# A change to a kernel

A Trainium2 kernel in raw Bass. Each change is traced through the code before it is run; then its result is given, and at the end why.

## The inputs

From the reference program:

~~~python
D_MODEL = 1024
BATCH = 1
SEQ = 512
DEPTH = 1
DEC_BATCH = 8
DEC_SEQ = 4
PAST_LEN = 4096
PAGE_SIZE = 128
S5_WIDTH = D_MODEL // 2
S5_GROUP = 16
S5_GROUPS = S5_WIDTH // S5_GROUP
S5_STATE = 64
MLA_HEADS = 8
QK_NOPE = 64
QK_ROPE = 32
V_DIM = 64
Q_LORA = 384
KV_LORA = 256
ROPE_BASE = 10000.0
Q_BLOCK = 128
D_FF = 2816
NORM_EPS = 1e-6
IN_WIDTH = S5_WIDTH + Q_LORA + KV_LORA + QK_ROPE + 2 * D_MODEL
SPLITS = (S5_WIDTH, S5_WIDTH + Q_LORA, S5_WIDTH + Q_LORA + KV_LORA,
          S5_WIDTH + Q_LORA + KV_LORA + QK_ROPE, S5_WIDTH + Q_LORA + KV_LORA + QK_ROPE + D_MODEL)
kernel_name = "hybrid_s5_mla_macaron_step"
~~~

The reference program's inputs, by name, type and shape:

~~~text
x_prompt: float32 [1, 512, 1024]
x_sample: float32 [8, 4, 1024]
cache_latent: float32 [1, 320, 128, 256]
cache_k_rope: float32 [1, 320, 128, 32]
state_ssm_re: float32 [1, 8, 32, 64]
state_ssm_im: float32 [1, 8, 32, 64]
page_table: int32 [8, 32]
g_ffn1: float32 [1, 1024]
w_ffn1_gate: float32 [1, 1024, 2816]
w_ffn1_up: float32 [1, 1024, 2816]
w_ffn1_down: float32 [1, 2816, 1024]
g_mix: float32 [1, 1024]
w_in: float32 [1, 1024, 3232]
s5_a_re: float32 [1, 32, 64]
s5_a_im: float32 [1, 32, 64]
s5_log_dt: float32 [1, 32]
s5_b_re: float32 [1, 32, 64, 16]
s5_b_im: float32 [1, 32, 64, 16]
s5_c_re: float32 [1, 32, 16, 64]
s5_c_im: float32 [1, 32, 16, 64]
s5_d: float32 [1, 32, 16]
w_glu: float32 [1, 512, 512]
b_glu: float32 [1, 512]
w_a_out: float32 [1, 512, 1024]
g_q: float32 [1, 384]
w_uq: float32 [1, 384, 8, 96]
g_kv: float32 [1, 256]
w_uk: float32 [1, 256, 8, 64]
w_uv: float32 [1, 256, 8, 64]
w_b_out: float32 [1, 512, 1024]
w_out: float32 [1, 1024, 1024]
g_ffn2: float32 [1, 1024]
w_ffn2_gate: float32 [1, 1024, 2816]
w_ffn2_up: float32 [1, 1024, 2816]
w_ffn2_down: float32 [1, 2816, 1024]
g_final: float32 [1024]
~~~

## The kernel

This version passes the check below. Parts that the changes do not touch are left out, as marked.

~~~python
import math
import numpy as np
import concourse.bass as bass
from concourse import mybir
FP = mybir.dt.float32
FR = mybir.dt.float32r
U32 = mybir.dt.uint32
I32 = mybir.dt.int32
ALU = mybir.AluOpType
ACT = mybir.ActivationFunctionType
AX = mybir.AxisListType
P = 128
D_MODEL, SEQ, DEC_BATCH, DEC_SEQ = 1024, 512, 8, 4
NEW = DEC_BATCH * DEC_SEQ
TOK = SEQ + NEW
HALF = TOK // 2
KC = D_MODEL // P
# ... lines 18 to 20 left out
UC = S5_WIDTH // P
ST = S5_GROUPS * S5_STATE // P
SEG = 128
NSEG = SEQ // SEG
H, NOPE, ROPE, VD = 8, 64, 32, 64
Q_LORA, KV_LORA = 384, 256
QC, LC = Q_LORA // P, KV_LORA // P
# ... lines 28 to 33 left out
UPB = N_PAGES // UNIT
# ... lines 35 to 43 left out
def build(nc, a):
# ... lines 45 to 81 left out
    s5p = new("s5p", [24, ST])
# ... lines 83 to 86 left out
    stat = new("stat", [5, DEC_BATCH * (UPB + 1)])
# ... lines 88 to 112 left out
    RX, RH, RT, RF = 2 * KC * T4, 2 * max(BLOCKS) * T4, 8 * T4, 229344 - rf
    q = inside("q", [H, TOK], FP, rx, 0, RX)
    u = inside("u", [UC, TOK], FP, rh, 0, RH)
    ckv = inside("ckv", [LC, TOK], FP, rh, 4 * T4, RH)
# ... lines 117 to 122 left out
    w_uv = inside("w_uv", [LC, H * VD], FP, rh, 16 * T4 + 12800, RH)
# ... lines 124 to 128 left out
    rq = inside("rq", [TOK], FP, rt, 6 * T4, RT)
# ... lines 130 to 144 left out
    o_t = inside("o_t", [UC, TOK], FP, rt, 4 * T4, RT)
# ... lines 146 to 163 left out
    z_hi = inside("z_hi", [UC, TOK], FR, s5_at, 4 * T4, S5_SIZE)
# ... lines 165 to 173 left out
    olat = inside("olat", [LC, H, NEW], FP, s5_at, 8 * T4 + 5120, S5_SIZE)
# ... lines 175 to 181 left out
    m_hi = inside("m_hi", [KC, TOK], FR, rh, 0, RH)
    m_lo = at("m_lo", [KC, TOK], FR, s5_at)
# ... lines 184 to 194 left out
    (ARE, AIM, LDT, DT, MAG, TH, NTURN, SINT, SHALF, COST, ABR, ABI, DEN, KRE, KIM, TA, TB, NR, C7, NS7, S7) = range(21)
    GU = [2 * n for n in BLOCKS]
    S_MIX = 2 * D_FF // P + 2 * KC
    S_Q = S_MIX + 10
    S_GLU = S_Q + H // 2
# ... lines 200 to 205 left out
    T_GLU = T_Q + H
    T_V = T_GLU + UC
    T_H = T_V + 4
    T_B = T_H + 3 * H
    T_OUT = T_B + 2 * KC
# ... lines 211 to 227 left out
    N_FFN1, N_MIX, N_KV, N_Q, N_FFN2, N_FIN = range(6)
# ... lines 229 to 255 left out
    S = type("Sems", (), sem)
# ... lines 257 to 259 left out
    def _(sp):
# ... lines 261 to 296 left out
        sp.wait_ge(S.tile_done, S_MIX)
# ... lines 298 to 313 left out
        sp.wait_ge(S.tile_done, T_Q)
        load(bw[:, :, :, :], a["b_w"], S.b_in)
        unit(0)
        sp.wait_ge(S.tile_done, T_GLU)
        load(newmask[0:HT, :], a["newmask"], S.mask_in)
        load(n_h0[:, :, :, :], a["h0"], S.h0_in)
        sp.wait_ge(S.evac, T_GLU)
        sp.wait_ge(S.q_done, H)
        for v in range(1, DEC_BATCH * UPB):
            unit(v)
            if v == 3:
                sp.wait_ge(S.kvn_done, LC)
# ... lines 326 to 329 left out
        sp.wait_ge(S.rot_done, ST)
# ... lines 331 to 345 left out
    def _(act):
# ... lines 347 to 351 left out
        def split_hi(s, tiles, i=0, n=None):
# ... lines 353 to 356 left out
            if tiles is not None:
                act.wait_ge(S.tile_done, tiles)
            nc.scalar.copy(w_hi[:, s % 2, 0:n, :], raw[:, s % NRAW, 0:n, :]).then_inc(S.hi_done, 1)
        def split_next(s):
            split_hi(s, last_tile(s - 2) + 1)
# ... lines 362 to 371 left out
        def ffn(s0, t0, f0, norm, g_next, norm_next):
            s, t, f = s0, t0, f0
            for b, nb in enumerate(BLOCKS):
                def gate_up(i, last=False):
                    for r in range(4):
# ... lines 377 to 381 left out
                        if r % 2 == 0:
                            act.wait_ge(S.evac, t + r + 1 + 4 * i)
                            nc.scalar.activation(silu[:, j, :], gate[:, j, :], ACT.Silu).then_inc(S.silu_done, 1)
                        else:
                            act.wait_ge(S.hid_done, f + j + 1 + 2 * i)
                            nc.scalar.copy(hid_hi[:, 2 * i + j, :], hid[:, j, :]).then_inc(S.hidh_done, 1)
# ... lines 388 to 391 left out
                gate_up(nb // 2 - 1, last=True)
# ... lines 393 to 395 left out
                for m in range(KC):
                    split_hi(s + m + 2, t + m + 1)
                    if b == 1:
                        act.wait_ge(S.evac, t + m + 1)
# ... lines 400 to 407 left out
        def s5_parameters():
            act.wait_ge(S.s5_in, 48)
            nc.scalar.activation(s5p[:, DT, :], s5p[:, LDT, :], ACT.Exp).then_inc(S.s5_act, 1)
            act.wait_ge(S.s5_dve, 1)
            nc.scalar.activation(s5p[:, MAG, :], s5p[:, TA, :], ACT.Exp).then_inc(S.s5_act, 1)
            act.wait_ge(S.s5_dve, 2)
            nc.scalar.activation(s5p[:, SINT, :], s5p[:, TH, :], ACT.Sin)
            nc.scalar.activation(s5p[:, SHALF, :], s5p[:, TH, :], ACT.Sin, scale=0.5).then_inc(S.s5_act, 1)
# ... lines 416 to 427 left out
        for i in range(10):
            split_hi(t + i + 2, t + i + 1)
            if i == 0:
                root(N_MIX, 0, D_MODEL)
            if i == 3:
                act.wait_ge(S.evac, t + 3)
                for k in range(LC):
# ... lines 435 to 448 stand in the diff
        act.wait_ge(S.new_nm, 1)
        nc.scalar.activation(p_new[0:HT, :], s_new[0:HT, :], ACT.Exp).then_inc(S.new_exp, 1)
        def unit_exp(v):
            c = column(v)
# ... lines 453 to 455 left out
            nc.scalar.activation(p_n[:, v % 2, :], e[:, v % 2, 0:UJ * PAGE], ACT.Exp, bias=stat[:, 0, c:c + 1],
                                 accum_out=stat[:, 1, c:c + 1]).then_inc(S.un_exp, 1)
            nc.scalar.activation(stat[:, 3, c:c + 1], stat[:, 2, c:c + 1], ACT.Exp)
        unit_exp(0)
        for v in range(DEC_BATCH * UPB):
            act.wait_ge(S.un_t, v + 1)
            if v >= 2:
                act.wait_ge(S.un_pv, v - 1)
# ... lines 464 to 481 stand in the diff
        for i in range(UC):
            for k in (2 * i, 2 * i + 1):
                nc.scalar.activation(xb_hi[:, k, :], h[:, k, :], ACT.Copy, scale=gains[:, G_MIX + k:G_MIX + k + 1]).then_inc(S.xhi_done, 1)
            if i % 2 == 1:
                split_next(S_GLU + i // 2 + 2)
            act.wait_ge(S.evac, T_GLU + i + 1)
# ... lines 488 to 490 left out
        glu_product(UC - 1)
        def turned(n):
# ... lines 493 to 496 left out
            nc.scalar.copy(pt_p[:, n % 2, 0:w], e[:, 2, 0:w]).then_inc(S.pt_done, 1)
        def gates(t, count):
            for x in range(2):
                act.wait_ge(S.evac, t + x + 1)
                nc.scalar.activation(gate_m[:, x, :], gate_m[:, x, :], ACT.Tanh, scale=0.5).then_inc(S.gate_done, 1)
        for n in range(4 * H):
# ... lines 503 to 507 left out
            nc.scalar.activation(p_p[:, n % 2, 0:w], e[:, n % 2, 0:w], ACT.Exp, bias=stat[:, 0, n:n + 1],
                                 accum_out=stat[:, 1, n:n + 1]).then_inc(S.exp_done, 1)
            if n >= 1:
                turned(n - 1)
            if hd % 2 == 0 and i == 2:
                split_next(S_A + 3 * hd // 2 + 2)
            if hd % 2 == 1 and i == 0:
                gates(branch_tile(hd - 1), hd)
                split_next(S_A + 3 * (hd // 2) + 3)
            if hd % 2 == 0 and hd > 0 and i == 0:
                split_next(S_A + 3 * hd // 2 + 1)
        turned(4 * H - 1)
        split_next(S_B + 1)
        act.wait_ge(S.o_done, H)
        for c in range(UC):
            nc.scalar.copy(o_hi[:, c, :], o_t[:, c, :]).then_inc(S.oh_done, 1)
        act.wait_ge(S.kept, 32)
        def merged_hi(m):
            act.wait_ge(S.merged_done, m + 1)
            nc.scalar.activation(m_hi[:, m, :], merged[:, m % 2, :], ACT.Copy, scale=0.5).then_inc(S.mh_done, 1)
        for i in range(KC // 2):
            s, t = S_B + 3 * i, T_B + 4 * i
            split_next(s + 2)
            gates(t, None)
            split_next(s + 3)
# ... lines 533 to 538 left out
        for m in range(KC):
            split_hi(S_OUT + m + 2, T_OUT + m + 1)
            act.wait_ge(S.evac, T_OUT + m + 1)
# ... lines 542 to 546 left out
    def _(pool):
# ... lines 548 to 559 left out
        def ffn(t0, f0, norm_next):
            t, f = t0, f0
            for b, nb in enumerate(BLOCKS):
                with pool.Fori(0, nb // 2) as i:
                    for j in range(2):
                        pool.wait_ge(S.silu_done, f + j + 1 + 2 * i)
                        pool.wait_ge(S.evac, t + 2 * j + 2 + 4 * i)
# ... lines 567 to 575 left out
        def phase_table():
# ... lines 577 to 610 left out
            nc.gpsimd.tensor_scalar(s5p[:, NS7, :], s5e[:, m, 1, :], -1.0, None, ALU.mult).then_inc(S.table_done, 1)
        add_squares(N_FFN1, KC)
        ffn(0, 0, N_MIX)
        pool.wait_ge(S.evac, S_MIX + 1)
        nc.gpsimd.tensor_tensor(ktrig[:, :], kraw[:, :], trig[:, :], ALU.mult).then_inc(S.ktrig_done, 1)
        add_squares(N_KV, LC)
        add_squares(N_Q, QC)
        for hd in range(H):
            pool.wait_ge(S.evac, T_Q + hd + 1)
# ... lines 620 to 626 left out
        def sum_out(j):
            pool.wait_ge(S.bwd_done, j + 1)
# ... lines 629 to 632 left out
            nc.gpsimd.tensor_copy(s5p[:, 22:24, j], s_h[:, j % 2, :, SEQ - 1]).then_inc(S.h_done, 1)
        def gather(v):
            if v >= DEC_BATCH * UPB:
                return
            if v >= NKR:
                pool.wait_ge(S.un_pe, v - NKR + 1)
            for j in range(UJ):
                n = v * UJ + j
                nc.gpsimd.indirect_dma_start(kr[v % NKR][:, j, :], None, a["kr_src"],
                                             bass.IndirectOffsetOnAxis(ap=gidx32[:, n:n + 1].bitcast(U32), axis=0)
                                             ).then_inc(sem["rope_in%d" % (v % NKR)], 16)
        def sample_step(t):
            ar, ai = (s5p[:, x, :].rearrange("p (j o) -> p j o", o=1).to_broadcast([P, ST, DEC_BATCH]) for x in (ABR, ABI))
            now = [n_h[:, :, x, t::DEC_SEQ] for x in range(2)]
            xin = [n_x[:, :, x, t::DEC_SEQ] for x in range(2)]
            kre, kim = (s5p[:, x, :].rearrange("p (j o) -> p j o", o=1).to_broadcast([P, ST, DEC_BATCH]) for x in (KRE, KIM))
# ... lines 649 to 657 left out
            nc.gpsimd.tensor_tensor(n_tmp[:, 2], old[1], ar, ALU.mult)
            link(nc.gpsimd.tensor_tensor(n_tmp[:, 3], old[0], ai, ALU.mult))
            nc.gpsimd.tensor_tensor(n_tmp[:, 0], n_tmp[:, 0], n_tmp[:, 1], ALU.subtract)
            link(nc.gpsimd.tensor_tensor(n_tmp[:, 2], n_tmp[:, 2], n_tmp[:, 3], ALU.add))
            nc.gpsimd.tensor_tensor(now[0], n_tmp[:, 0], xin[0], ALU.add)
# ... lines 663 to 672 stand in the diff
            gather(v)
        pool.wait_ge(S.h0_in, 16)
        for j in range(ST):
            if j == 3:
                pool.wait_ge(S.nx_done, 4)
            if j + 1 < ST:
                sum_in(j + 1)
            sum_out(j)
            gather(2 * j + NKR)
            gather(2 * j + NKR + 1)
# ... lines 683 to 687 left out
        pool.wait_ge(S.h_done, ST)
        for x, (k, hh) in zip((NTURN, TH, SHALF, DEN), ((KRE, 22), (KIM, 23), (KRE, 23), (KIM, 22))):
            ins = nc.gpsimd.tensor_tensor(s5p[:, x, :], s5p[:, k, :], s5p[:, hh, :], ALU.mult)
        link(ins)
        nc.gpsimd.tensor_tensor(s5p[:, 22, :], s5p[:, NTURN, :], s5p[:, TH, :], ALU.subtract)
        nc.gpsimd.tensor_tensor(s5p[:, 23, :], s5p[:, SHALF, :], s5p[:, DEN, :], ALU.add).then_inc(S.h_last, 1)
        pool.wait_ge(S.ny_pe, 1)
        pool.wait_ge(S.y_pe, ST)
        pool.wait_ge(S.h_last, 1)
        for x in range(2):
            ins = nc.gpsimd.tensor_copy(k_h[NOPE:NOPE + ROPE, x, :], krope[NOPE:NOPE + ROPE, 0:SEQ])
        ins.then_inc(S.krope_cp, 1)
        pool.wait_ge(S.krope_cp, 1)
        for m in range(KC):
            pool.wait_ge(S.evac, T_B + 4 * (m // 2) + 2 + m % 2 + 1)
            if m >= 2:
                pool.wait_ge(S.m_ready, m - 1)
# ... lines 705 to 712 left out
    def _(dve):
# ... lines 714 to 718 left out
        def split_lo(s, i=0, n=None):
            if s >= S_END:
                return
            n = slot_chunks(s) if n is None else n
            dve.wait_ge(S.hi_done, s + 1 + 4 * i)
            nc.vector.tensor_tensor(w_lo[:, s % 2, 0:n, :], raw[:, s % NRAW, 0:n, :],
                                    w_hi[:, s % 2, 0:n, :].bitcast(FP), ALU.subtract).then_inc(S.lo_done, 1)
        def scaled_lo(dst, src, g, hi, done, value, inc):
            dve.wait_ge(done, value)
            nc.vector.scalar_tensor_tensor(out=dst, in0=src, scalar=gains[:, g:g + 1], in1=hi.bitcast(FP),
                                           op0=ALU.mult, op1=ALU.subtract).then_inc(inc, 1)
        def inverse(norm, dst, link_it=True):
            dve.wait_ge(S.rms_done, norm + 1)
            ins = nc.vector.reciprocal(dst[:, :], rms[:, :])
            if link_it:
                link(ins)
        def scale_out(t, dst, by, lo=0, hi=P):
            dve.wait_ge(S.tile_done, t + 1)
            nc.vector.tensor_tensor(halves(dst), d[lo:hi, t % 2, :, 0:HALF], halves(by[lo:hi, :]), ALU.mult).then_inc(S.evac, 1)
        def ffn(s0, t0, f0, norm, g_next, x_count):
            s, t = s0, t0
            for b, nb in enumerate(BLOCKS):
                def gate_up(i, last=False):
                    for r in range(4):
# ... lines 743 to 746 left out
                        dve.wait_ge(S.tile_done, t + r + 1 + 4 * i)
                        nc.vector.tensor_tensor(halves(dst), d[:, r % 2, :, 0:HALF], halves(rstd[:, :]), ALU.mult).then_inc(S.evac, 1)
# ... lines 749 to 758 left out
                for m in range(KC):
                    split_lo(s + m + 2)
                    dve.wait_ge(S.tile_done, t + m + 1)
                    nc.vector.scalar_tensor_tensor(out=halves(h[:, m, :]), in0=dtile(t + m), scalar=0.5, in1=halves(h[:, m, :]),
                                                   op0=ALU.mult, op1=ALU.add).then_inc(S.evac, 1)
# ... lines 764 to 766 left out
        def s5_parameters():
            def p(x):
                return s5p[:, x, :]
# ... lines 770 to 773 left out
            link(nc.vector.tensor_tensor(p(TA), p(ARE), p(DT), ALU.mult))
# ... lines 775 to 791 left out
            tt(TA, AIM, AIM, ALU.mult)
            tt(DEN, DEN, TA, ALU.add)
            link(nc.vector.reciprocal(p(DEN), p(DEN)))
            link(nc.vector.tensor_scalar(p(NR), p(ABR), -1.0, None, ALU.add))
            tt(TA, NR, ARE, ALU.mult)
            tt(TB, ABI, AIM, ALU.mult)
            tt(TA, TA, TB, ALU.add)
            tt(KRE, TA, DEN, ALU.mult)
            tt(TA, ABI, ARE, ALU.mult)
            tt(TB, NR, AIM, ALU.mult)
            tt(TA, TA, TB, ALU.subtract)
            tt(KIM, TA, DEN, ALU.mult)
            nc.vector.engine_nop().then_inc(S.s5_dve, 1)
        dve.wait_ge(S.gains_in, 16)
        for k in range(KC):
# ... lines 807 to 809 left out
            if k < 2:
                split_lo(k)
        dve.wait_ge(S.consts_in, 112)
        ffn(0, 0, 0, N_FFN1, G_MIX, KC)
        t = S_MIX
        dests = [kraw, ckv[:, 0, :], ckv[:, 1, :], cq[:, 0, :], cq[:, 1, :], cq[:, 2, :]] + [u[:, c, :] for c in range(UC)]
        for i in range(10):
# ... lines 817 to 822 stand in the diff
                nc.vector.tensor_copy(halves(krope[:, :]), e[:, 0:2, 0:HALF]).then_inc(S.krope_done, 1)
            if i == 6:
                inverse(N_KV, rkv)
# ... lines 826 to 835 stand in the diff
            t = T_Q + hd
            if hd % 2 == 0:
                dve.wait_ge(S.tile_done, t + 1)
            dve.wait_ge(S.tile_done, t + 1)
            if hd >= 2:
                dve.wait_ge(S.q_done, hd - 1)
            nc.vector.tensor_tensor(halves(q[0:NOPE, hd, :]), d[0:NOPE, t % 2, :, 0:HALF], halves(rq[0:NOPE, :]), ALU.mult)
            nc.vector.tensor_tensor(halves(qparts[NOPE:NOPE + ROPE, hd % 2, 0, :]), d[NOPE:NOPE + ROPE, t % 2, :, 0:HALF],
                                    halves(trigq[NOPE:NOPE + ROPE, :]), ALU.mult)
            nc.vector.tensor_tensor(halves(qparts[NOPE:NOPE + ROPE, hd % 2, 1, :]), d[NOPE + ROPE:P, t % 2, :, 0:HALF],
                                    halves(trigq[NOPE + ROPE:P, :]), ALU.mult).then_inc(S.evac, 1)
            if hd % 2 == 1 and hd // 2 + 2 < H // 2:
                split_lo(S_Q + hd // 2 + 2)
# ... lines 849 to 864 left out
        for c in range(LC):
# ... lines 866 to 868 left out
        nc.vector.memset(stat[:, 0, 0::UPB + 1], -MASKED)
        nc.vector.memset(stat[:, 4, 0::UPB + 1], 0.0)
# ... lines 871 to 873 left out
        link(nc.vector.tensor_tensor(s_new[0:HT, :], e[0:HT, 3, 0:DEC_BATCH * NEW], newmask[0:HT, :], ALU.add))
        link(nc.vector.tensor_reduce(stat[0:HT, 0, 0::UPB + 1], by_batch, AX.X, ALU.max, negate=True))
        nm = stat[0:HT, 0, 0::UPB + 1].rearrange("p (b o) -> p b o", o=1).to_broadcast([HT, DEC_BATCH, NEW])
        nc.vector.tensor_tensor(by_batch, by_batch, nm, ALU.add).then_inc(S.new_nm, 1)
        nc.vector.tensor_copy(v_new[0:NEW, :], e[0:NEW, 3, 256:256 + KV_LORA]).then_inc(S.vnew_done, 1)
        dve.wait_ge(S.new_exp, 1)
        nc.vector.tensor_reduce(stat[0:HT, 4, 0::UPB + 1], p_new[0:HT, :].rearrange("p (b n) -> p b n", b=DEC_BATCH), AX.X, ALU.add)
        dve.wait_ge(S.new_t, 1)
        nc.vector.tensor_copy(pt_new[0:NEW, :], e[0:NEW, 2, 0:DEC_BATCH * HT]).then_inc(S.new_pt, 1)
# ... lines 883 to 885 left out
        def scan(j, segments):
            if segments[0] == 0:
                dve.wait_ge(S.in_done, j + 1)
                if j >= 1:
                    dve.wait_ge(S.bwd_done, j)
# ... lines 891 to 905 left out
        def backward(j):
            if j >= 1:
                dve.wait_ge(S.h_done, j)
# ... lines 909 to 913 left out
            nc.vector.tensor_tensor(seg(s_bwd[:, 3, :]), si, c, ALU.mult).then_inc(S.bwd_done, 1)
# ... lines 915 to 918 left out
        def unit_max(v):
# ... lines 920 to 922 left out
            link(nc.vector.tensor_reduce(stat[:, 2, one], e[:, v % 2, 0:UJ * PAGE], AX.X, ALU.max, negate=True))
            link(nc.vector.tensor_tensor(stat[:, 0, one], stat[:, 2, one], stat[:, 0, before], ALU.min))
            nc.vector.tensor_tensor(stat[:, 2, one], stat[:, 0, one], stat[:, 0, before], ALU.subtract).then_inc(S.un_nm, 1)
        def unit_add(v):
# ... lines 927 to 929 left out
            nc.vector.scalar_tensor_tensor(out=stat[:, 4, one], in0=stat[:, 4, before], scalar=stat[:, 3, one],
                                           in1=stat[:, 1, one], op0=ALU.mult, op1=ALU.add)
            nc.vector.scalar_tensor_tensor(out=o_n[:, b, :], in0=o_n[:, b, :], scalar=stat[:, 3, one],
                                           in1=e[:, 3, 0:KV_LORA], op0=ALU.mult, op1=ALU.add).then_inc(S.un_o, 1)
        def aside(v):
            if v < 4:
                dve.wait_ge(S.nx_pe, v + 1)
                nc.vector.tensor_copy(n_x[:, v::4, :, :], new_p.rearrange("p (c x n) -> p c x n", c=UC, x=2)).then_inc(S.nx_done, 1)
# ... lines 938 to 942 left out
        for v in range(DEC_BATCH * UPB):
# ... lines 944 to 946 left out
            elif j + 1 < ST:
# ... lines 948 to 958 left out
            if v == DEC_BATCH * UPB - 4:
                dve.wait_ge(S.ny_pe, 1)
                for c in range(UC):
                    ins = nc.vector.scalar_tensor_tensor(out=y[:, c, SEQ:TOK], in0=u[:, c, SEQ:TOK], scalar=gains[:, DSKIP + c:DSKIP + c + 1],
                                                         in1=y_n[:, c * NEW:(c + 1) * NEW], op0=ALU.mult, op1=ALU.add)
                ins.then_inc(S.ny_done, 1)
        last = slice(UPB, None, UPB + 1)
        nc.vector.tensor_scalar(s5p[:, NR, 0:8], stat[:, 0, last], -1.0, None, ALU.mult).then_inc(S.c_max, 1)
        dve.wait_ge(S.c_t, 1)
        link(nc.vector.tensor_reduce(comb[0:8, 0:HT], e[0:8, 0, 0:P].rearrange("p (g n) -> p n g", g=GRP), AX.X, ALU.max))
        nc.vector.tensor_copy(comb[0:8, 128:256].rearrange("p (g n) -> p g n", g=GRP),
                              comb[0:8, 0:HT].rearrange("p (o n) -> p o n", o=1).to_broadcast([8, GRP, HT])).then_inc(S.c_b, 1)
# ... lines 971 to 984 stand in the diff
        for b in range(DEC_BATCH):
            ins = nc.vector.tensor_scalar(o_n[:, b, :], o_n[:, b, :], s5p[:, NR, 8 + b:9 + b], None, ALU.mult)
        ins.then_inc(S.c_o, 1)
        def glu_product(i):
            dve.wait_ge(S.glu_act, i + 1)
            nc.vector.scalar_tensor_tensor(out=y[:, i, :], in0=gate_m[:, i % 2, :], scalar=1.0, in1=y[:, i, :],
                                           op0=ALU.add, op1=ALU.mult).then_inc(S.zg_done, 1)
            dve.wait_ge(S.gh_done, i + 1)
            nc.vector.scalar_tensor_tensor(out=g_lo[:, i, :], in0=y[:, i, :], scalar=0.5, in1=g_hi[:, i, :].bitcast(FP),
                                           op0=ALU.mult, op1=ALU.subtract).then_inc(S.g_ready, 1)
# ... lines 995 to 1000 stand in the diff
                split_lo(S_GLU + i // 2 + 2)
            dve.wait_ge(S.tile_done, T_GLU + i + 1)
            nc.vector.tensor_scalar(halves(gate_m[:, i % 2, :]), dtile(T_GLU + i), gains[:, BGLU + i:BGLU + i + 1], None,
                                    ALU.add).then_inc(S.evac, 1)
# ... lines 1005 to 1020 stand in the diff
            nc.vector.tensor_copy(k_h[0:NOPE, hd % 2, :], d[0:NOPE, t % 2, 0, :]).then_inc(S.evac, 1)
        def inverse_sum(n):
            dve.wait_ge(S.exp_done, n + 1)
            link(nc.vector.reciprocal(stat[:, 2, n:n + 1], stat[:, 1, n:n + 1]))
            if n >= 2:
                dve.wait_ge(S.t_pe, n - 1)
            nc.vector.tensor_scalar(diag[:, n % 2, :], ident[:, :], stat[:, 2, n:n + 1], None, ALU.mult).then_inc(S.diag_done, 1)
        def attended(hd):
            dve.wait_ge(S.o_pe, 4 * hd + 4)
            lo = VD * (hd % 2)
            nc.vector.tensor_copy(o_t[lo:lo + VD, hd // 2, 0:SEQ], e[lo:lo + VD, 3, :]).then_inc(S.o_done, 1)
        def branch(t, hd, x, dst):
            if hd % 2 == 0:
                scale_out(t + x, gate_m[:, x, :], rstd)
            else:
                dve.wait_ge(S.gate_done, hd + x)
                dve.wait_ge(S.tile_done, t + x + 1)
                nc.vector.scalar_tensor_tensor(out=halves(dst), in0=halves(gate_m[:, x, :]), scalar=1.0, in1=dtile(t + x),
                                               op0=ALU.add, op1=ALU.mult).then_inc(S.evac, 1)
        keys(0)
        for n in range(4 * H):
# ... lines 1042 to 1044 left out
            nc.vector.tensor_reduce(stat[:, 0, n:n + 1], e[:, n % 2, 0:w], AX.X, ALU.max, negate=True).then_inc(S.nm_done, 1)
# ... lines 1046 to 1053 left out
            if hd % 2 == 0 and i == 3:
                split_lo(S_A + 3 * hd // 2 + 2)
            if hd % 2 == 1 and i == 1:
                split_lo(S_A + 3 * (hd // 2) + 3)
            if hd % 2 == 0 and hd > 0 and i == 1:
                split_lo(S_A + 3 * hd // 2 + 1)
# ... lines 1060 to 1063 left out
        split_lo(S_B + 1)
        attended(H - 1)
        for c in range(UC):
            dve.wait_ge(S.oh_done, c + 1)
            nc.vector.tensor_tensor(o_lo[:, c, :], o_t[:, c, :], o_hi[:, c, :].bitcast(FP), ALU.subtract).then_inc(S.o_ready, 1)
        def merged_lo(m):
            dve.wait_ge(S.mh_done, m + 1)
            nc.vector.scalar_tensor_tensor(out=m_lo[:, m, :], in0=merged[:, m % 2, :], scalar=0.5, in1=m_hi[:, m, :].bitcast(FP),
                                           op0=ALU.mult, op1=ALU.subtract).then_inc(S.m_ready, 1)
# ... lines 1073 to 1086 left out
        for m in range(KC):
            t = T_OUT + m
            split_lo(S_OUT + m + 2)
            dve.wait_ge(S.tile_done, t + 1)
            nc.vector.tensor_tensor(halves(h[:, m, :]), dtile(t), halves(h[:, m, :]), ALU.add).then_inc(S.evac, 1)
# ... lines 1092 to 1099 left out
    def _(pe):
        mm = nc.tensor.matmul
        def products(par, pos, c0, nk, xh, xl, m=P, wait_x=None, value=0, columns=(0, 1)):
            for k in range(nk):
                if wait_x is not None:
                    pe.wait_ge(wait_x, value + k + 1)
                for w, x in ((w_hi, xh), (w_hi, xl), (w_lo, xh)):
                    for b in columns:
                        first = k == 0 and x is xh and w is w_hi
                        stop = k == nk - 1 and w is w_lo
                        ins = mm(d[0:m, par, b, 0:HALF], w[:, pos, c0 + k, 0:m], x[:, k, b * HALF:(b + 1) * HALF], start=first, stop=stop)
            return ins
        def tile(s, t, pos, c0, nk, xh, xl, i_s=0, i_t=0, free=True, **kw):
            pe.wait_ge(S.lo_done, s + 1 + i_s)
            if free:
                pe.wait_ge(S.evac, t - 1 + i_t)
            products(t % 2, pos, c0, nk, xh, xl, **kw).then_inc(S.tile_done, 1)
        def column_sums(norm, bank, before=None):
# ... lines 1118 to 1120 left out
            for b in range(2):
                ins = mm(e[:, bank + b, 0:HALF], ones[:, :], m_sum[:, b * HALF:(b + 1) * HALF], start=True, stop=True)
            ins.then_inc(S.ss_done, 1)
        def ffn(s0, t0, f0, norm, x_count, before):
            s, t, f = s0, t0, f0
            for b, nb in enumerate(BLOCKS):
                wx = dict(wait_x=S.x_ready, value=x_count) if b == 0 else {}
                tile(s, t, 0, 0, KC, x_hi, x_lo, free=t > 0, **wx)
# ... lines 1129 to 1135 left out
                tile(s, t, 0, 0, nb, hid_hi, hid_lo, wait_x=S.hidl_done, value=f - nb)
# ... lines 1137 to 1143 left out
        for i in range(10):
            wx = dict(wait_x=S.x_ready, value=KC) if i == 0 else {}
            tile(t + i, t + i, i % 2, 0, KC, x_hi, x_lo, **wx)
            if i == 0:
                column_sums(N_MIX, 0, (S.rms_done, N_FFN1 + 1))
            if i == 4:
                pe.wait_ge(S.ktrig_done, 1)
                pe.wait_ge(S.rms_done, N_MIX + 1)
                for b in range(2):
# ... lines 1153 to 1159 stand in the diff
                pe.wait_ge(S.fwd_done, j)
            lo, c = 32 * (j % 4), j // 4
            mm(x_s[:, x, :], bw[lo:lo + 32, x, c, :], u[lo:lo + 32, c, 0:SEQ], start=True, stop=True).then_inc(S.x_pe, 1)
        def latent_queries(hd):
            pe.wait_ge(S.evac, T_Q + hd + 1)
            for c in range(LC):
                mm(e[:, 0, c * 256 + hd * NEW:c * 256 + (hd + 1) * NEW], w_ukt[0:NOPE, hd, c * P:(c + 1) * P],
                   q[0:NOPE, hd, SEQ:TOK], start=True, stop=True)
        pe.wait_ge(S.mixw_in, 48)
        for hd in range(H):
            wx = dict(wait_x=S.cq_ready, value=0) if hd == 0 else {}
            tile(S_Q + hd // 2, T_Q + hd, (S_Q + hd // 2) % 2, 3 * (hd % 2), QC, cq_hi, cq_lo, **wx)
# ... lines 1172 to 1181 left out
        mm(e[:, 1, 0:256], ropesum[NOPE:NOPE + ROPE, :],
           q[NOPE:NOPE + ROPE, :, SEQ:TOK].rearrange("p h (b t) -> p b h t", b=DEC_BATCH), start=True, stop=True).then_inc(S.qlat_pe, 1)
        pe.wait_ge(S.qlat_done, 1)
        for b in range(DEC_BATCH):
            o = e[0:HT, 3, b * NEW:(b + 1) * NEW]
            for c in range(LC):
                mm(o, qlat[:, c, b, :], ckv[:, c, SEQ:TOK], start=c == 0, stop=False)
            ins = mm(o, qrep[0:ROPE, b, :], krope[0:ROPE, SEQ:TOK], start=False, stop=True)
        for c in range(LC):
            ins = mm(e[0:NEW, 3, 256 + c * P:256 + (c + 1) * P], ckv[:, c, SEQ:TOK], ident[:, :], start=True, stop=True)
        ins.then_inc(S.new_s, 1)
        def new_values(b, out):
            return mm(out, pt_new[0:NEW, b * HT:(b + 1) * HT], v_new[0:NEW, :], start=True, stop=True)
        def outputs(j):
# ... lines 1196 to 1198 left out
            pe.wait_ge(S.h_done, j + 1)
            mm(y_s[lo:lo + 32, :], kc[:, 0, j, :], s_h[:, j % 2, 0, :], start=True, stop=False)
            mm(y_s[lo:lo + 32, :], kc[:, 1, j, :], s_h[:, j % 2, 1, :], start=False, stop=True).then_inc(S.y_pe, 1)
        def unit_scores(v):
# ... lines 1203 to 1207 left out
            for c in range(LC):
                for g in range(GRP):
                    mm(e[32 * g:32 * g + 32, x, 0:UJ * PAGE], qlat[:, c, b, :], kv[v % NKV][:, g::GRP, c * PAGE:(c + 1) * PAGE],
# ... lines 1211 to 1222 left out
        def unit_values(v):
# ... lines 1224 to 1226 left out
            for j in range(UJ):
                for g in range(GRP):
                    ins = mm(e[32 * g:32 * g + 32, 3, 0:KV_LORA], pt_n[:, v % 2, j * P + 32 * g:j * P + 32 * g + 32],
                             kv[v % NKV][:, GRP * j + g, 2 * PAGE:2 * PAGE + KV_LORA], start=j == 0, stop=j == UJ - 1)
            ins.then_inc(S.un_pv, 1)
        def aside(v):
            if v < 4:
# ... lines 1234 to 1236 left out
                for c in range(UC):
                    for x in range(2):
                        o = (2 * c + x) * NEW
                        ins = mm(new_p[:, o:o + NEW], bw[rows, x, c, :], u[rows, c, SEQ:TOK], start=True, stop=True)
# ... lines 1241 to 1246 left out
        def keep_warm(out, columns):
            mm(out[:, 512 - columns:512], ident[:, :], trig[:, 0:columns], start=True, stop=True)
        def sample_outputs():
            pe.wait_ge(S.nh_done, 1)
            pe.wait_ge(S.new_done, DEC_BATCH)
            for j in range(ST):
                lo = 32 * (j % 4)
                o = y_n[lo:lo + 32, (j // 4) * NEW:(j // 4 + 1) * NEW]
                mm(o, cre[:, j, :], n_h[:, j, 0, :], start=True, stop=False)
                ins = mm(o, cim[:, j, :], n_h[:, j, 1, :], start=False, stop=True)
# ... lines 1257 to 1259 left out
        for b in range(DEC_BATCH):
            ins = mm(e[0:NEW, 2, b * HT:(b + 1) * HT], p_new[0:HT, b * NEW:(b + 1) * NEW], ident[0:HT, 0:HT], start=True, stop=True)
# ... lines 1262 to 1268 left out
        for v in range(DEC_BATCH * UPB):
            j = v // 2
            unit_turn(v)
            if v % 2 == 0 and j + 1 < ST:
                state_inputs(j + 1, 0)
# ... lines 1274 to 1280 stand in the diff
                state_inputs(j + 1, 1)
            if v % 2 == 1 and j >= 1:
                outputs(j - 1)
            if v:
                pe.wait_ge(S.un_o, v)
            keep_warm(e[:, 3, :], 256)
# ... lines 1287 to 1289 left out
        def glu(i):
            s = S_GLU + i // 2
            wx = dict(wait_x=S.z_ready, value=0) if i == 0 else {}
            tile(s, T_GLU + i, s % 2, 4 * (i % 2), UC, z_hi, z_lo, **wx)
        pe.wait_ge(S.c_max, 1)
        mm(e[0:8, 0, 0:P], s5p[:, NR, 0:8], ident[:, :], start=True, stop=True).then_inc(S.c_t, 1)
# ... lines 1296 to 1304 stand in the diff
            for b in range(DEC_BATCH):
                o = c * 256 + b * HT
                ins = mm(e[:, 0, o:o + HT], o_n[:, b, c * P:(c + 1) * P], groupsum[:, 0:HT], start=True, stop=True)
# ... lines 1308 to 1318 stand in the diff
            for c in range(LC):
# ... lines 1320 to 1325 stand in the diff
            for c in range(LC):
                ins = mm(d[0:NOPE, t % 2, 0, :], w_uk[:, c, hd * NOPE:(hd + 1) * NOPE], ckv[:, c, 0:SEQ],
                         start=c == 0, stop=c == LC - 1)
            ins.then_inc(S.tile_done, 1)
        def scores(n):
            hd, i = n // 4, n % 4
            if i == 0:
                pe.wait_ge(S.evac, key_tile(hd) + 1)
            if n >= 2:
                pe.wait_ge(S.exp_done, n - 1)
            mm(e[:, n % 2, 0:(i + 1) * P], q[0:NOPE + ROPE, hd, i * P:(i + 1) * P], k_h[0:NOPE + ROPE, hd % 2, 0:(i + 1) * P],
               start=True, stop=False)
            mm(e[:, n % 2, i * P:(i + 1) * P], ident[:, :], causal[:, :], start=False, stop=True).then_inc(S.s_pe, 1)
        def turn(n):
# ... lines 1340 to 1342 left out
            for k in range(n % 4 + 1):
                ins = mm(e[:, 2, k * P:(k + 1) * P], p_p[:, n % 2, k * P:(k + 1) * P], diag[:, n % 2, :], start=True, stop=True)
            ins.then_inc(S.t_pe, 1)
        def values(n):
# ... lines 1347 to 1351 left out
            for k in range(i + 1):
                ins = mm(e[lo:lo + VD, 3, i * P:(i + 1) * P], v_p[:, k, hd * VD:(hd + 1) * VD], pt_p[:, n % 2, k * P:(k + 1) * P],
                         start=k == 0, stop=k == i)
            ins.then_inc(S.o_pe, 1)
        def branch(hd, i):
# ... lines 1357 to 1359 left out
            if hd == 1 and i == 0:
                pe.wait_ge(S.g_ready, UC)
            if b == 0:
                pe.wait_ge(S.lo_done, s + 1)
                pe.wait_ge(S.evac, t - 1)
            if hd % 2 == 0:
                ins = products(t % 2, s % 2, 0, KC, xb_hi, xb_lo, columns=(b,))
            else:
                ins = products(t % 2, s % 2, UC * x, UC, g_hi, g_lo, columns=(b,))
            if b == 1:
                ins.then_inc(S.tile_done, 1)
        pe.wait_ge(S.krope_cp, 1)
        keys(0)
        pe.wait_ge(S.c_ot, 1)
# ... lines 1374 to 1388 left out
        for i in range(KC // 2):
            s, t = S_B + 3 * i, T_B + 4 * i
            if i:
                tile(s, t, s % 2, 0, KC, xb_hi, xb_lo)
            tile(s + 1, t + 1, (s + 1) % 2, 0, KC, xb_hi, xb_lo)
            if i == 0:
# ... lines 1395 to 1404 stand in the diff
def chunks(w):
    k, m = w.shape
    return w.reshape(k // 128, 128, m // 128, 128).transpose(2, 1, 0, 3).reshape(m // 128, 128, k)
def columns(v):
    return v.reshape(-1, 128).T
def laid_out(i):
# ... lines 1411 to 1414 left out
    x = np.concatenate([i["x_prompt"].reshape(SEQ, D_MODEL), i["x_sample"].reshape(NEW, D_MODEL)])
# ... lines 1416 to 1433 left out
    glu = pair(chunks(one["w_glu"]))
# ... lines 1435 to 1437 left out
    out["w_post"] = np.concatenate([glu, branch(w_in[:, g0:g0 + D_MODEL], one["w_a_out"]),
                                    branch(w_in[:, g0 + D_MODEL:], one["w_b_out"]), chunks(one["w_out"])])
    out["w_ukt"] = one["w_uk"].transpose(2, 1, 0)
    out["w_uk"] = one["w_uk"].reshape(LC, P, H * NOPE).transpose(1, 0, 2)
    out["w_uv"] = one["w_uv"].reshape(LC, P, H * VD).transpose(1, 0, 2)
# ... lines 1443 to 1445 left out
    states = lambda v: v.reshape(-1, ST, P)
    dt = np.broadcast_to(one["s5_log_dt"][:, None], (S5_GROUPS, S5_STATE))
    out["s5par"] = np.concatenate([states(v) for v in (one["s5_a_re"], one["s5_a_im"], dt)]).transpose(2, 0, 1)
    def block_diagonal(v):
        o = np.zeros((2, S5_STATE, ST, 2, S5_GROUP), f32)
        for g in range(2):
            o[g, :, :, g, :] = v[g::2].transpose(1, 0, 2)
        return o.reshape(P, ST, 2 * S5_GROUP)
# ... lines 1454 to 1483 left out
def kernel(**inputs):
# ... lines 1485 to 1494 left out
    y, ckv, kr = tokens(r["y_out"]), tokens(r["ckv_out"]), r["krope_out"].T
# ... lines 1496 to 1502 left out
~~~

## The check

Each version is built for the chip and then run in the instruction-level simulator with its race detector on. The run must end, and the outputs must be finite and agree with the reference within bounds. A version can fail by a data race, a semaphore race, a deadlock, NaN or inf, wrong values, a read of memory that it has not written, or a refusal by the build. The simulator fills memory that was never written with NaN and refuses most reads of bytes that still belong to an earlier tile.

## Change 1, to the kernel above

~~~diff
--- before.py
+++ after.py
@@ -435,14 +435,14 @@
                     square(N_KV, k, ckv[:, k, :])
             if i == 5:
                 root(N_KV, 2, KV_LORA)
-            if i == 7:
+            if i == 6:
                 act.wait_ge(S.evac, t + 6)
                 act.wait_ge(S.sum_done, SUM0[N_KV] + 1)
                 for k in range(QC):
                     square(N_Q, k, cq[:, k, :])
                     nc.scalar.activation(cq_hi[:, k, :], cq[:, k, :], ACT.Copy,
                                          scale=gains[:, G_Q + k:G_Q + k + 1]).then_inc(S.cqh_done, 1)
-            if i == 9:
+            if i == 8:
                 root(N_Q, 2, Q_LORA)
         for p in range(H // 2 - 2):
             split_hi(S_Q + p + 2, T_Q + 2 * p + 2)
@@ -464,18 +464,20 @@
             nc.scalar.copy(pt_n[:, v % 2, :], e[:, 2, 0:UJ * P]).then_inc(S.un_pt, 1)
             if v + 1 < DEC_BATCH * UPB:
                 unit_exp(v + 1)
-        act.wait_ge(S.c_max, 2)
-        nc.scalar.activation(s5p[:, TA, 0:8], s5p[:, TB, 0:8], ACT.Exp).then_inc(S.c_f, 1)
         act.wait_ge(S.ny_done, 1)
-        act.wait_ge(S.bwd_done, ST)
         for c in range(UC):
             act.wait_ge(S.skip_done, c + 1)
             nc.scalar.activation(y[:, c, :], y[:, c, :], ACT.Gelu_apprx_tanh).then_inc(S.gelu_done, 1)
-            act.wait_ge(S.gelu_done, c + 1)
-            nc.scalar.copy(z_hi[:, c, :], y[:, c, :]).then_inc(S.zh_done, 1)
-            if c >= 2:
-                act.wait_ge(S.h_done, ST)
-                split_next(S_GLU + c - 2)
+            for k in range(3) if c == 2 else (range(3, 4) if c == 3 else ()):
+                if k == 0:
+                    act.wait_ge(S.bwd_done, ST)
+                act.wait_ge(S.gelu_done, k + 1)
+                nc.scalar.copy(z_hi[:, k, :], y[:, k, :]).then_inc(S.zh_done, 1)
+                if k % 2 == 1:
+                    act.wait_ge(S.h_done, ST)
+                    split_next(S_GLU + k // 2)
+        act.wait_ge(S.c_max, 2)
+        nc.scalar.activation(s5p[:, TA, 0:8], s5p[:, TB, 0:8], ACT.Exp).then_inc(S.c_f, 1)
         def glu_product(i):
             act.wait_ge(S.zg_done, i + 1)
             nc.scalar.activation(g_hi[:, i, :], y[:, i, :], ACT.Copy, scale=0.5).then_inc(S.gh_done, 1)
@@ -663,10 +665,10 @@
             link(nc.gpsimd.tensor_tensor(now[1], n_tmp[:, 2], xin[1], ALU.add))
         pool.wait_ge(S.idx_done, 1)
         pool.wait_ge(S.tile_done, T_GLU)
+        gather(0)
         nc.gpsimd.memset(o_n[:, :, :], 0.0).then_inc(S.o_clear, 1)
+        gather(1)
         sum_in(0)
-        gather(0)
-        gather(1)
         gather(2)
         pool.wait_ge(S.new_pt, 1)
         for v in range(OWN_KR, NKR):
@@ -817,6 +819,8 @@
             split_lo(t + i + 2)
             if i == 0:
                 inverse(N_MIX, rstd)
+            if i == 9:
+                inverse(N_Q, rq)
             scale_out(t + i, dests[i][:, :], rstd)
             if i == 5:
                 dve.wait_ge(S.krot_done, 1)
@@ -826,10 +830,9 @@
                 for c in range(LC):
                     nc.vector.scalar_tensor_tensor(out=ckv[:, c, :], in0=ckv[:, c, :], scalar=gains[:, G_KV + c:G_KV + c + 1],
                                                    in1=rkv[:, :], op0=ALU.mult, op1=ALU.mult).then_inc(S.kvn_done, 1)
-            if i == 8:
+            if i == 7:
                 for c in range(QC):
                     scaled_lo(cq_lo[:, c, :], cq[:, c, :], G_Q + c, cq_hi[:, c, :], S.cqh_done, c + 1, S.cq_ready)
-        inverse(N_Q, rq)
         link(nc.vector.tensor_scalar(rq[:, :], rq[:, :], SCALE, None, ALU.mult))
         link(nc.vector.tensor_tensor(trigq[:, :], trig[:, :], rq[:, :], ALU.mult))
         for hd in range(H):
@@ -971,14 +974,14 @@
         dve.wait_ge(S.c_lt, 1)
         nc.vector.tensor_tensor(s5p[:, TB, 0:8], s5p[:, NR, 0:8], e[:, 1, 0:8], ALU.subtract).then_inc(S.c_max, 1)
         add_skip(UC - 1)
-        dve.wait_ge(S.c_f, 1)
-        nc.vector.tensor_tensor(s5p[:, TB, 8:16], s5p[:, TA, 0:8], stat[:, 4, last], ALU.mult).then_inc(S.c_w, 1)
         dve.wait_ge(S.nls, 16)
         for c in range(UC):
             dve.wait_ge(S.zh_done, c + 1)
             nc.vector.tensor_tensor(z_lo[:, c, :], y[:, c, :], z_hi[:, c, :].bitcast(FP), ALU.subtract).then_inc(S.z_ready, 1)
-            if c >= 2:
-                split_lo(S_GLU + c - 2)
+            if c % 2 == 1:
+                split_lo(S_GLU + c // 2)
+        dve.wait_ge(S.c_f, 1)
+        nc.vector.tensor_tensor(s5p[:, TB, 8:16], s5p[:, TA, 0:8], stat[:, 4, last], ALU.mult).then_inc(S.c_w, 1)
         dve.wait_ge(S.c_u, 1)
         link(nc.vector.reciprocal(s5p[:, TA, 8:16], e[:, 2, 0:8]))
         link(nc.vector.tensor_tensor(s5p[:, NR, 8:16], s5p[:, TA, 8:16], s5p[:, TA, 0:8], ALU.mult))
@@ -995,6 +998,10 @@
         for i in range(UC):
             if i == 2:
                 dve.wait_ge(S.c_olat, 1)
+                for c in range(LC):
+                    ins = nc.vector.tensor_copy(olat[:, c].rearrange("p h (b t) -> p b h t", b=DEC_BATCH),
+                                                e[:, 0, c * 256:(c + 1) * 256].rearrange("p (b h t) -> p b h t", b=DEC_BATCH, h=H))
+                ins.then_inc(S.c_olat_sb, 1)
             for k in (2 * i, 2 * i + 1):
                 scaled_lo(xb_lo[:, k, :], h[:, k, :], G_MIX + k, xb_hi[:, k, :], S.xhi_done, 2 * KC + k + 1, S.x_ready)
             if i % 2 == 1:
@@ -1005,16 +1012,11 @@
             if i >= 1:
                 glu_product(i - 1)
         glu_product(UC - 1)
-        dve.wait_ge(S.c_olat, 1)
-        for c in range(LC):
-            ins = nc.vector.tensor_copy(olat[:, c].rearrange("p h (b t) -> p b h t", b=DEC_BATCH),
-                                        e[:, 0, c * 256:(c + 1) * 256].rearrange("p (b h t) -> p b h t", b=DEC_BATCH, h=H))
-        ins.then_inc(S.c_olat_sb, 1)
+        dve.wait_ge(S.c_uv, 1)
+        nc.vector.tensor_copy(o_t[:, :, SEQ:TOK], e[:, 1, 0:UC * NEW].rearrange("p (c n) -> p c n", c=UC)).then_inc(S.c_ot, 1)
         for k in range(4):
             dve.wait_ge(S.tile_done, T_V + k + 1)
             nc.vector.tensor_copy(v_p[:, k, :], d[:, (T_V + k) % 2, 0, :]).then_inc(S.evac, 1)
-        dve.wait_ge(S.c_uv, 1)
-        nc.vector.tensor_copy(o_t[:, :, SEQ:TOK], e[:, 1, 0:UC * NEW].rearrange("p (c n) -> p c n", c=UC)).then_inc(S.c_ot, 1)
         def keys(hd):
             t = key_tile(hd)
             dve.wait_ge(S.tile_done, t + 1)
@@ -1153,7 +1155,7 @@
                     ins = mm(e[:, b, 0:HALF], ropesum[0:2 * ROPE, :], ktrig[0:2 * ROPE, b * HALF:(b + 1) * HALF], start=True, stop=True)
                 ins.then_inc(S.krot_done, 1)
                 column_sums(N_KV, 2)
-            if i == 8:
+            if i == 7:
                 column_sums(N_Q, 2, (S.rms_done, N_KV + 1))
         def state_inputs(j, x):
             if j >= 1:
@@ -1274,7 +1276,7 @@
             aside(v)
             if v:
                 pe.wait_ge(S.un_pt, v)
-            keep_warm(e[:, (v + 1) % 2, :], 512)
+            keep_warm(e[:, (v + 1) % 2, :], 384)
             if v + 1 < DEC_BATCH * UPB:
                 unit_scores(v + 1)
             if v % 2 == 0 and j + 1 < ST:
@@ -1296,9 +1298,9 @@
         pe.wait_ge(S.c_b, 1)
         mm(e[:, 1, 0:8], comb[0:8, 128:256], ident[0:8, 0:8], start=True, stop=True).then_inc(S.c_lt, 1)
         outputs(ST - 1)
+        glu(0)
         pe.wait_ge(S.c_w, 1)
         mm(e[:, 2, 0:8], groupsum[:, :], s5p[:, TB, 8:16], start=True, stop=True).then_inc(S.c_u, 1)
-        glu(0)
         glu(1)
         pe.wait_ge(S.c_o, 1)
         for c in range(LC):
@@ -1308,11 +1310,6 @@
         ins.then_inc(S.c_olat, 1)
         glu(2)
         glu(3)
-        for k in range(4):
-            pe.wait_ge(S.evac, T_V + k - 1)
-            for c in range(LC):
-                ins = mm(d[:, (T_V + k) % 2, 0, :], ckv[:, c, k * P:(k + 1) * P], w_uv[:, c, :], start=c == 0, stop=c == LC - 1)
-            ins.then_inc(S.tile_done, 1)
         pe.wait_ge(S.c_olat_sb, 1)
         for hd in range(H):
             lo = VD * (hd % 2)
@@ -1320,6 +1317,11 @@
                 ins = mm(e[lo:lo + VD, 1, (hd // 2) * NEW:(hd // 2 + 1) * NEW], w_uv[:, c, hd * VD:(hd + 1) * VD], olat[:, c, hd, :],
                          start=c == 0, stop=c == LC - 1)
         ins.then_inc(S.c_uv, 1)
+        for k in range(4):
+            pe.wait_ge(S.evac, T_V + k - 1)
+            for c in range(LC):
+                ins = mm(d[:, (T_V + k) % 2, 0, :], ckv[:, c, k * P:(k + 1) * P], w_uv[:, c, :], start=c == 0, stop=c == LC - 1)
+            ins.then_inc(S.tile_done, 1)
         def keys(hd):
             t = key_tile(hd)
             pe.wait_ge(S.evac, t - 1)
@@ -1395,10 +1397,10 @@
                 pe.wait_ge(S.o_ready, UC)
             tile(s + 2, t + 2, s % 2, 0, UC, o_hi, o_lo)
             tile(s + 2, t + 3, s % 2, UC, UC, o_hi, o_lo)
-        pe.wait_ge(S.m_ready, KC)
         for m in range(KC):
             s = S_OUT + m
-            tile(s, T_OUT + m, s % 2, 0, KC, m_hi, m_lo)
+            wx = dict(wait_x=S.m_ready, value=0) if m == 0 else {}
+            tile(s, T_OUT + m, s % 2, 0, KC, m_hi, m_lo, **wx)
         ffn(S_FFN2, T_FFN2, D_FF // P, N_FFN2, 3 * KC, (S.o_done, H))
         column_sums(N_FIN, 0, (S.rms_done, N_FFN2 + 1))
     block.__exit__(None, None, None)
~~~

### Trace

1. The hunks in order.
 - ACT: `square(N_Q…)` and the `cq_hi` copies move from i=7 to i=6. `root(N_Q, 2, Q_LORA)` moves from i=9 to i=8.
 - ACT tail: `c_max`/`c_f` moves behind the Gelus. The `z_hi` copies are grouped at c=2 (k=0,1,2) and c=3 (k=3).
 - Pool: `gather(0)` goes before the `o_n` memset, `gather(1)` before `sum_in(0)`.
 - DVE: `inverse(N_Q, rq)` moves into i=9; `cq_lo` moves from i=8 to i=7. `c_w` moves behind `z_lo`. The `olat` copy moves to i=2 of the GLU loop. `o_t` for the samples moves before the `v_p` evacuations.
 - PE: `column_sums(N_Q)` moves from i=8 to i=7. `keep_warm` takes 384 columns. `glu(0)` goes before `c_w`. The T_V tiles go behind `c_uv`. The first output tile waits on `m_ready` per chunk.

2. Are the `cq` inputs complete at ACT i=6? With t = S_MIX, `act.wait_ge(S.evac, t + 6)` covers destinations 0 to 5, namely kraw, ckv0, ckv1, cq0, cq1 and cq2. `sum_done` for N_KV still precedes the squares. `cq_hi` then feeds DVE i=7 through `cqh_done` c+1. Data are complete.

3. Can the earlier sums deadlock? PE i=7 issues tile t+7, then the N_Q sums. Their squares are in ACT i=6, whose `split_hi(t+8, t+7)` needs only tile t+6. ACT i=8 root needs `tile_done` t+9, so tile t+8, which needs `lo_done` t+9 (DVE i=6) and `evac` t+7 (DVE i=6). DVE i=9 then waits for that root before `scale_out(t+9)`. Tile t+9 needs `evac` t+8 from DVE i=7. No cycle.

4. Who still reads `rms` when the N_Q root writes it? `inverse` executes `nc.vector.reciprocal(dst[:, :], rms[:, :])`, a single buffer. The N_KV inverse is in DVE i=6, after `split_lo(t+8)` (`lo_done` t+9) and after `scale_out(t+6)` (`evac` t+7).
 Before the change, root N_Q followed `split_hi(t+11, t+10)`. `tile_done` t+10 means tile t+9, which waited for `lo_done` t+10. That increment is `split_lo(t+9)` in DVE i=7, behind the inverse. The read was ordered, subject to DVE's in-order completion.

5. The same chain after the change: root N_Q follows `split_hi(t+10, t+9)`. `tile_done` t+9 means tile t+8. Its waits are `lo_done` t+9 and `evac` t+7. Both increments belong to DVE i=6 instructions placed before `inverse(N_KV, rkv)`. Neither says that the reciprocal has read `rms`.

6. Does another path close it? The N_Q sums take `(S.rms_done, N_KV + 1)`, which is ACT's own write of rms, not DVE's read. They also depend on squares that wait only for `evac` t+6 and `sum_done`. `cqh_done` runs from ACT to DVE. `kvn_done` comes after the inverse, but its printed waiter is SP at v=3, much later. A raw-slot reload for s=t+10 can rest only on an earlier `lo_done`. The body of `root` and the head of `column_sums` are left out; the printed inverse has only `link`, with no named increment toward ACT. On the printed lines, DVE's read of `rms` and ACT's next write are unordered. In time, a whole tile of 48 matmuls lies between them, so values would probably survive; the ordering edge is still missing.

7. `rq` written at i=9: the producer wait is `rms_done` N_Q+1 and the link follows. It lies at rt + 6·T4; the other occupants of that region are left out. The arithmetic order is sound.

8. Gelu tail: c=2 gives zh 1, 2, 3 with `split_next(S_GLU)` at k=1; c=3 gives zh 4 with `split_next(S_GLU+1)`. `bwd_done` ST precedes the first `z_hi`. DVE's c=1 `split_lo(S_GLU)` and c=3 `split_lo(S_GLU+1)` match two GLU slots. DVE has already issued `add_skip(UC-1)` and the second `c_max` before waiting for zh. ACT then gives c_f, DVE c_w, and PE has needed only `z_ready` and `lo_done` for `glu(0)`. This closes.

9. Gathers: slots 0 and 1 are addressed before the memset, after the same `idx_done` and `tile_done` waits. The reuse wait starts at `v >= NKR`. The memset touches `o_n`, not `kr`. The `OWN_KR` loop remains later, for shared slots.

10. `olat`: the wait on `c_olat` stands before the new copy, and PE reaches `c_olat` before `glu(2)`. The copy reads e bank 0. Its destination begins at 8·T4+5120, while `z_hi` occupies 4·T4 to 8·T4, so those are disjoint although glu(2) and glu(3) still read `z_hi`. The placement of `z_lo` is left out. `c_olat_sb` guards the `w_uv` products.

11. T_V order: PE issues c_uv first and DVE waits for c_uv first, then both run four tiles. `evac` T_V−1 and T_V are satisfied by GLU evacuations. Neither side waits on the other's later half.

12. `keep_warm(…, 384)` writes columns 128 to 511 of the same bank before `unit_scores`, a subset of the old write, with `start=True`. Its position and waits stay the same.

13. `m_ready`: value 0 gives waits 1 to 8 over k=0…7. DVE increments after `m_lo[:, m]`, itself after `mh_done` m+1, so both halves of chunk k exist. Products of k=0 may run while later chunks are written, in other bytes. Later tiles inherit the final value 8.

14. The Trainium skill's Bass-independent overview states that engines have separate instruction streams and synchronize only through semaphores, so the long matmul time is no ordering. The missing `rms` edge in steps 4 to 6 is the earliest fault and exists on every schedule. The rest closes or rests on unprinted placements. The forecast is a data race on `rms`, with the doubt that an unprinted wait in `root` may close it.

Verdict before the run: it fails with a data race (chance of passing: 37 in 100).

### Result

The version failed with a data race.

~~~text
RaceCondition: Single-core race (core 0)
WRITE(m_rms_95) without proper synchronization with prior op READ(m_rms_95) which is DVE instruction #187, but this WRITE is only synchronized with DVE instructions through #186.
Prior Instruction I-5110 : DVE Reciprocal wait:S[rms_done]>=3 out=[dt.float32@rkv_97_set:[[544, 128], [1, 544]]] in=[dt.float32@m_rms_95_set:[[544, 128], [1, 544]]]  update:S[dve_own]++1
Current Instruction I-2916 : ACT Activation wait:S[ss_done]>=4 out=[dt.float32@m_rms_95_set:[[544, 128], [1, 544]]] in=[dt.float32@e_set+1024:[[2048, 128], [512, 2], [1, 272]], dt.float32@lane_65_set+1:[[2, 128], [1, 1]], 0.0026041666666666665, 0] func=ActivationFunctionType.Sqrt  update:S[rms_done]++1
~~~

## Trying a fix

Steps 4 to 6 found it. DVE #187, `Reciprocal` into `rkv`, reads `rms` for N_KV; ACT's Sqrt, scale 1/384, is the N_Q root now at `i == 8`, ordered only through #186. The root must wait for `kvn_done`, incremented behind the linked reciprocal.

~~~diff
--- before.py
+++ after.py
@@ -444,4 +444,5 @@
                                          scale=gains[:, G_Q + k:G_Q + k + 1]).then_inc(S.cqh_done, 1)
             if i == 8:
+                act.wait_ge(S.kvn_done, LC)
                 root(N_Q, 2, Q_LORA)
         for p in range(H // 2 - 2):
~~~

DVE reaches `kvn_done` only after its link on the reciprocal, so the wait orders that read before the N_Q write. DVE's `i == 6` needs the N_KV root of ACT `i == 5` and `split_hi` up to `i == 6`, both earlier, so no cycle arises. The reported race may hide another: the placements of `rq`, `z_lo` and `olat` are unprinted. That doubt is moderate. Chance of passing: 79 in 100.

The patched version passed the check.

The run confirms that the printed edge removes the reported race, with the change's other moves kept; the patched version was not run on a chip. The patch cures the fault. It rules out any overlap of the N_Q root with the two `ckv` scalings; a wait for 1 instead of `LC` would also lie behind the linked reciprocal, but it was not run. That `link` waits for the reciprocal rests on its left-out body. The forecast of the try is wrong that the placements of `rq` and `olat` are unprinted: the kernel prints both offsets, and of the three only the placement of `z_lo` is left out. No other move was tested alone.

## Why change 1 failed

The overview page of the Trainium skill decides the case: engines run in parallel and are ordered through semaphores, not by elapsed time. Before the change, `lo_done` S_MIX+10, given behind the inverse, protected the read of the single `rms` buffer.

The unordered pair exists on the chip too. Whether its timing would ever let the write land before the read is not run; a whole tile usually lies between, so harm is unclear.

The trace in hindsight. The forecast was right, by the real cause. Steps 4 to 6 decided it, and the message's count agrees with them.

Step 6 left open whether the unprinted body of `root` or head of `column_sums` held a further wait. The reported race settles that doubt: nothing there ordered the write behind the read.

Step 9 is wrong about slot 1: only `gather(0)` stands before the `o_n` memset, and `gather(1)` follows it, as step 1 says. Step 7 is wrong that the other occupants of the region of `rq` are left out: `o_t` is printed, placed from `rt` + 4·T4 on. Neither slip bears on the race. The patched version passed with the other moves in place, so the check found no second fault behind the first.

To carry over. When a write to a single reused buffer moves earlier, recount which increments of each reading engine it is then ordered behind, and check that one of them is given by that engine's last read of the old value, or by a compute instruction or drain after it.
